# A change to a kernel

A Trainium2 kernel in Tile. Each change is traced through the code before it is run; then its result is given, and at the end why.

## The inputs

From the reference program:

~~~python
D_MODEL = 1024
BATCH = 1
SEQ = 1024
DEPTH = 2
PLE_DIM = 256
ROPE_THETA = 500000.0
MAX_POS_OFFSET = 4096
A_HEAD_DIM = 64
A_HEADS = D_MODEL // (2 * A_HEAD_DIM)
A_ROT = A_HEAD_DIM // 4
A_PATTERNS = ((128, 1), (512, 4), (2048, 16))
B_HEADS = D_MODEL // 128
B_Q_LORA = 3 * D_MODEL // 8
B_KV_LORA = D_MODEL // 4
B_NOPE = 64
B_ROPE = 32
B_V = 64
C_HEAD_DIM = 64
C_HEADS = D_MODEL // (2 * C_HEAD_DIM)
C_ROT = C_HEAD_DIM // 4
D_FF = 256 * math.ceil(8 * D_MODEL / 3 / 256)
CONV_WIDTH = 3
Q_BLOCK = 128
LN_EPS = 1e-5
RMS_EPS = 1e-6
NEG_INF = -1e30
N_AB = (DEPTH + 1) // 2
N_C = DEPTH // 2
ALPHA = (2 * DEPTH) ** 0.25
BETA = (8 * DEPTH) ** -0.25
A_WIDTH = A_HEADS * A_HEAD_DIM
AB_IN = 3 * A_WIDTH + B_Q_LORA + B_KV_LORA + B_ROPE
AB_MIX = A_WIDTH + B_HEADS * B_V
C_QK = C_HEADS * 2 * C_HEAD_DIM
C_MIX = C_HEADS * 2 * C_HEAD_DIM
kernel_name = "hybrid_dilated_mla_diff_encoder"
~~~

The reference program's inputs, by name, type and shape:

~~~text
x: float32 [1, 1024, 1024]
p: float32 [2, 1, 1024, 256]
positions: int32 [1, 1024]
ab_w_in: float32 [1, 1024, 2208]
ab_q_norm: float32 [1, 384]
ab_w_q_up: float32 [1, 384, 768]
ab_kv_norm: float32 [1, 256]
ab_w_kv_up: float32 [1, 256, 1024]
ab_w_out: float32 [1, 1024, 1024]
c_w_qkv: float32 [1, 1024, 3072]
c_lambda: float32 [1, 4, 64]
c_subln: float32 [1, 128]
c_w_out: float32 [1, 1024, 1024]
ln_mix_g: float32 [2, 1024]
ln_mix_b: float32 [2, 1024]
ffn_w_gate: float32 [2, 1024, 2816]
ffn_w_up: float32 [2, 1024, 2816]
ffn_conv_w: float32 [2, 3, 2816]
ffn_conv_b: float32 [2, 2816]
ffn_w_down: float32 [2, 2816, 1024]
ln_ffn_g: float32 [2, 1024]
ln_ffn_b: float32 [2, 1024]
ple_w_gate: float32 [2, 1024, 1024]
ple_w_proj: float32 [2, 256, 1024]
~~~

## The kernel

This version passes the check below.

~~~python
import math
from contextlib import ExitStack
import concourse.bass as bass
import concourse.tile as tile
from concourse import bass_utils, mybir
from concourse._compat import with_exitstack
F32 = mybir.dt.float32
F32R = mybir.dt.float32r
I32 = mybir.dt.int32
AF = mybir.ActivationFunctionType
ALU = mybir.AluOpType
AX = mybir.AxisListType
P = 128
NT = 8
NK = 8
NF = 22
ALPHA = 4.0 ** 0.25
LN_EPS = 1e-5
RMS_EPS = 1e-6
B_SCALE = 96.0 ** -0.5
LAM_INIT = 0.8 - 0.6 * math.exp(-0.3)
N_UNITS = 36
GRP = 2
@with_exitstack
def tile_hybrid_encoder(
    ctx: ExitStack,
    tc: tile.TileContext,
    x_in: bass.AP,
    xT_in: bass.AP,
    pT_in: bass.AP,
    pos: bass.AP,
    invf: bass.AP,
    ident_in: bass.AP,
    mask_in: bass.AP,
    w_a: bass.AP,
    w_cq: bass.AP,
    w_ckv: bass.AP,
    w_qup: bass.AP,
    w_kvup: bass.AP,
    gain_b: bass.AP,
    w_abo: bass.AP,
    w_c: bass.AP,
    lam_in: bass.AP,
    subln: bass.AP,
    w_co: bass.AP,
    ln_mg: bass.AP,
    ln_mb: bass.AP,
    ln_fg: bass.AP,
    ln_fb: bass.AP,
    w_gate: bass.AP,
    w_up: bass.AP,
    conv: bass.AP,
    w_down: bass.AP,
    w_ple: bass.AP,
    w_pp: bass.AP,
    out: bass.AP,
):
    nc = tc.nc
    cp = ctx.enter_context(tc.tile_pool(name="cp", bufs=1))
    sm = ctx.enter_context(tc.tile_pool(name="sm", bufs=6))
    up = ctx.enter_context(tc.tile_pool(name="up", bufs=N_UNITS))
    ps = ctx.enter_context(tc.tile_pool(name="ps", bufs=2, space=bass.MemoryType.PSUM))
    dr = ctx.enter_context(tc.tile_pool(name="dr", bufs=1, space=bass.MemoryType.DRAM))
    count = [0]
    def nm(s):
        count[0] += 1
        return f"{s}_{count[0]}"
    def unit(s, shape, dt=F32):
        return up.tile(shape, dt, tag="u", name=nm(s))
    def runit(s, shape):
        return unit(s, shape, F32R)
    class Region:
        def __init__(self, kb):
            self.cm = tc.tile_pool(name=nm("rg"), bufs=8 if kb == 3 else 6)
            self.pool = self.cm.__enter__()
        def tile(self, s, shape, dt=F32R):
            return self.pool.tile(shape, dt, tag="r", name=nm(s))
        def raw(self, s, shape):
            return self.pool.tile(shape, F32, tag="raw", name=nm(s), bufs=2)
        def close(self):
            self.cm.__exit__(None, None, None)
    region = [None]
    def new_region(kb):
        if region[0] is not None:
            region[0].close()
        region[0] = Region(kb)
    def rtile(s, shape, dt=F32R):
        return region[0].tile(s, shape, dt)
    def small(s, shape, dt=F32, bufs=6):
        return sm.tile(shape, dt, tag=s, name=nm(s), bufs=bufs)
    def mid1(s, shape, dt=F32, tag="nat"):
        return sm.tile(shape, dt, tag=tag, name=nm(s), bufs=3 if tag == "nat" else 2)
    def mid2(s, shape, dt=F32):
        return sm.tile(shape, dt, tag="mid2", name=nm(s), bufs=4)
    def big(s, shape, dt=F32):
        return sm.tile(shape, dt, tag="big", name=nm(s), bufs=1)
    def bank(s):
        return ps.tile([P, 512], F32, tag="b", name=nm(s), bufs=4)
    def banks2(s):
        return ps.tile([P, 1024], F32, tag="s", name=nm(s), bufs=2)
    def f32(ap):
        return ap.bitcast(F32)
    def blocks(ap):
        return ap.rearrange("p (k q) -> p k q", q=P)
    def tk(t):
        return slice((t % 4) * P, (t % 4) * P + P)
    def pool_copy(o, i):
        nc.gpsimd.tensor_scalar(o, i, 1.0, 1.0, op0=ALU.mult, op1=ALU.mult)
    def lo_part(lo, src, hi):
        nc.vector.tensor_tensor(lo, src, f32(hi), op=ALU.subtract)
    def split(raw, h, l, hi=None, lo=None):
        if hi is nc.scalar:
            nc.scalar.copy(h, raw)
        else:
            pool_copy(h, raw)
        (lo or nc.vector).tensor_tensor(l, raw, f32(h), op=ALU.subtract)
    def load_split(dram, shape, s, make=runit, hi=None, lo=None):
        r = region[0].raw(s + "r", shape)
        nc.sync.dma_start(out=r, in_=dram)
        h, l = make(s + "h", shape), make(s + "l", shape)
        split(r, h, l, hi, lo)
        return h, l
    def mm3(o, lh, ll, rh, rl, start, stop):
        nc.tensor.matmul(o, lhsT=lh, rhs=rh, start=start, stop=False)
        nc.tensor.matmul(o, lhsT=lh, rhs=rl, start=False, stop=False)
        nc.tensor.matmul(o, lhsT=ll, rhs=rh, start=False, stop=stop)
    def transpose(o, i):
        nc.tensor.transpose(o, in_=i, identity=ident)
    ident = cp.tile([P, P], F32, name="ident")
    nc.sync.dma_start(out=ident, in_=ident_in)
    ones = cp.tile([P, P], F32, name="ones")
    nc.vector.memset(ones, 1.0)
    mhalf = cp.tile([P, 1], F32, name="mhalf")
    nc.vector.memset(mhalf, -0.5)
    eps_ln = cp.tile([P, 1], F32, name="eps_ln")
    nc.vector.memset(eps_ln, LN_EPS)
    C2a = cp.tile([P, NT, 16], F32, name="C2a")
    S2a = cp.tile([P, NT, 16], F32, name="S2a")
    C2b = cp.tile([P, NT, 32], F32, name="C2b")
    S2b = cp.tile([P, NT, 32], F32, name="S2b")
    def rope_tables():
        shp = [P, NT, 24]
        post = cp.tile([P, NT], I32, name="post")
        nc.sync.dma_start(out=post, in_=pos)
        posf = cp.tile([P, NT], F32, name="posf")
        nc.vector.tensor_copy(posf, post)
        iv = cp.tile([P, 24], F32, name="iv")
        nc.sync.dma_start(out=iv, in_=invf.partition_broadcast(P))
        ang = mid1("ang", shp)
        nc.vector.tensor_tensor(
            ang, posf.unsqueeze(2).to_broadcast(shp), iv.unsqueeze(1).to_broadcast(shp), op=ALU.mult
        )
        two_pi = 2.0 * math.pi
        big_c = 12582912.0
        c1 = 6.28125
        c2 = 1.9350051879882812e-3
        c3 = two_pi - c1 - c2
        res = []
        for quarter, shift in ((0.0, 0.0), (0.25, math.pi / 2)):
            k = mid2("k", shp)
            r = mid1("r", shp)
            nc.vector.tensor_scalar(k, ang, 1.0 / two_pi, quarter, op0=ALU.mult, op1=ALU.add)
            nc.vector.tensor_scalar(k, k, big_c, None, op0=ALU.add)
            nc.vector.tensor_scalar(k, k, big_c, None, op0=ALU.subtract)
            for j, c in enumerate((c1, c2, c3)):
                nc.vector.scalar_tensor_tensor(r, k, -c, r if j else ang, op0=ALU.mult, op1=ALU.add)
            if shift:
                nc.vector.tensor_scalar(r, r, shift, None, op0=ALU.add)
            nc.vector.tensor_scalar(r, r, 3.1415925, -3.1415925, op0=ALU.min, op1=ALU.max)
            nc.scalar.activation(r, r, AF.Sin)
            res.append(r)
        sn, cs = res
        for half in range(2):
            nc.vector.tensor_copy(C2a[:, :, half * 8:half * 8 + 8], cs[:, :, 0:8])
            nc.vector.tensor_copy(C2b[:, :, half * 16:half * 16 + 16], cs[:, :, 8:24])
        nc.vector.tensor_scalar(S2a[:, :, 0:8], sn[:, :, 0:8], -1.0, None, op0=ALU.mult)
        nc.vector.tensor_copy(S2a[:, :, 8:16], sn[:, :, 0:8])
        nc.vector.tensor_scalar(S2b[:, :, 0:16], sn[:, :, 8:24], -1.0, None, op0=ALU.mult)
        nc.vector.tensor_copy(S2b[:, :, 16:32], sn[:, :, 8:24])
    def rope(src, dst, c2, s2, n, half):
        shp = [P, n, 2 * half]
        t1 = small("rope1", shp, bufs=2)
        t2 = small("rope2", shp, bufs=2)
        cb = c2.unsqueeze(1).to_broadcast(shp)
        sb = s2.unsqueeze(1).to_broadcast(shp)
        eng = nc.gpsimd
        eng.tensor_tensor(t1, src, cb, op=ALU.mult)
        eng.tensor_tensor(t2[:, :, 0:half], src[:, :, half:2 * half], sb[:, :, 0:half], op=ALU.mult)
        eng.tensor_tensor(t2[:, :, half:2 * half], src[:, :, 0:half], sb[:, :, half:2 * half], op=ALU.mult)
        if len(dst.shape) == 4:
            shp = [P, n, dst.shape[2], 2 * half]
            eng.tensor_tensor(dst, t1.unsqueeze(2).to_broadcast(shp), t2.unsqueeze(2).to_broadcast(shp), op=ALU.add)
        else:
            eng.tensor_tensor(dst, t1, t2, op=ALU.add)
    convt = cp.tile([P, 2, NF, 4], F32, name="convt")
    gain = cp.tile([P, 5], F32, name="gain")
    sub = cp.tile([P, 1], F32, name="sub")
    lam2 = cp.tile([P, 2], F32, name="lam2")
    neglam = cp.tile([P, 1], F32, name="neglam")
    def constants():
        nc.sync.dma_start(out=convt, in_=conv)
        nc.sync.dma_start(out=gain, in_=gain_b)
        nc.sync.dma_start(out=sub, in_=subln)
        nc.vector.tensor_scalar(sub, sub, 1.0 - LAM_INIT, None, op0=ALU.mult)
        lamt = mid1("lamt", [P, 4, 64])
        nc.sync.dma_start(out=lamt, in_=lam_in.partition_broadcast(P))
        for i in range(2):
            nc.vector.tensor_tensor(lamt[:, 2 * i, :], lamt[:, 2 * i, :], lamt[:, 2 * i + 1, :], op=ALU.mult)
            nc.vector.tensor_reduce(out=lam2[:, i:i + 1], in_=lamt[:, 2 * i, :], axis=AX.X, op=ALU.add)
        nc.scalar.activation(lam2, lam2, AF.Exp)
        nc.vector.tensor_tensor(neglam, lam2[:, 1:2], lam2[:, 0:1], op=ALU.subtract)
        nc.vector.tensor_scalar(neglam, neglam, LAM_INIT, None, op0=ALU.subtract)
    mix = [dr.tile([NK, P, 1024], F32, name=f"mix{i}") for i in range(2)]
    xres = dr.tile([NT, P, 1024], F32, name="xres")
    def transposed(xn, put):
        for b in range(2):
            pt = blocks(bank("xt"))
            for j in range(4):
                k = 4 * b + j
                transpose(pt[:, j, :], xn[:, k * P:(k + 1) * P])
            put(b, pt)
    class XTok:
        def __init__(self):
            self.h, self.l = [None] * NT, [None] * NT
        def put(self, t, xn):
            self.h[t] = runit("xth", [P, NK, P])
            self.l[t] = runit("xtl", [P, NK, P])
            def put(b, pt):
                h, l = self.h[t][:, 4 * b:4 * b + 4, :], self.l[t][:, 4 * b:4 * b + 4, :]
                nc.scalar.copy(h, pt)
                lo_part(l, pt, h)
            transposed(xn, put)
        def load(self, t):
            self.raw = unit("x0r", [P, NK, P])
            nc.sync.dma_start(out=self.raw, in_=xT_in[t])
        def split(self, t):
            self.h[t], self.l[t] = runit("xth", [P, NK, P]), runit("xtl", [P, NK, P])
            nc.scalar.copy(self.h[t], self.raw)
            lo_part(self.l[t], self.raw, self.h[t])
        def tok(self, k, t):
            return self.h[t][:, k, :], self.l[t][:, k, :]
    class XHalf:
        def __init__(self):
            self.h, self.l = [None] * 2, [None] * 2
        def put(self, t, xn):
            hf = t // 4
            if t % 4 == 0:
                self.h[hf] = [runit("xhh", [P, 2, 512]) for _ in range(4)]
                self.l[hf] = [runit("xhl", [P, 2, 512]) for _ in range(4)]
            def put(b, pt):
                for j in range(2):
                    h = self.h[hf][2 * b + j][:, :, tk(t)]
                    l = self.l[hf][2 * b + j][:, :, tk(t)]
                    nc.scalar.copy(h, pt[:, 2 * j:2 * j + 2, :])
                    lo_part(l, pt[:, 2 * j:2 * j + 2, :], h)
            transposed(xn, put)
        def half(self, k, hf):
            return self.h[hf][k // 2][:, k % 2, :], self.l[hf][k // 2][:, k % 2, :]
    class PT:
        def __init__(self):
            self.h = [runit("pth", [P, 4, 256]) for _ in range(2)]
            self.l = [runit("ptl", [P, 4, 256]) for _ in range(2)]
        def put(self, t, pr):
            sl = slice((t % 2) * P, (t % 2) * P + P)
            def put(b, pt):
                nc.scalar.copy(self.h[b][:, :, sl], pt)
                lo_part(self.l[b][:, :, sl], pt, self.h[b][:, :, sl])
            transposed(pr, put)
        def at(self, k):
            return self.h[k // 4][:, k % 4, :], self.l[k // 4][:, k % 4, :]
    def exp_rows(dst, s, negmax, l):
        nc.scalar.activation(dst, s, AF.Exp, bias=negmax, scale=1.0, accum_out=l)
    def av_pair(vat, odd, pt, oT, q4):
        po = bank("av")[:, 0:256]
        for k in range(NK):
            h, l = pt.at(k)
            nc.tensor.matmul(po, lhsT=vat(k), rhs=h, start=k == 0, stop=False)
            nc.tensor.matmul(po, lhsT=vat(k), rhs=l, start=False, stop=k == NK - 1)
        m, c = (slice(64, 128), slice(0, 64)) if odd else (slice(0, 64), slice(64, 128))
        tmp = mid1("avt", [P, 256], tag="avt")
        nc.scalar.copy(tmp[m, :], po[c, :])
        nc.vector.tensor_tensor(oT[m, q4 * 256:q4 * 256 + 256], po[m, :], tmp[m, :], op=ALU.add)
    def pipeline(items, fill):
        n = len(items)
        items[0].prep()
        items[1].prep()
        items[0].a()
        pending = None
        for i in range(n):
            if i + 2 < n:
                items[i + 2].prep()
            if i + 1 < n:
                items[i + 1].a()
            fill(i)
            if pending is not None:
                pending.c()
                pending = None
            items[i].b()
            if items[i].t % 2 == 1:
                pending = items[i]
        pending.c()
    def spread(steps, first, last):
        n = max(1, last - first + 1)
        state = [0]
        def fill(i):
            want = len(steps) if i >= last else (max(0, i - first + 1) * len(steps)) // n
            while state[0] < want:
                steps[state[0]]()
                state[0] += 1
        return fill
    class Block64:
        def __init__(self, xt, wdram, is_a):
            self.xt, self.wdram, self.is_a = xt, wdram, is_a
            self.ks, self.v, self.q = [None] * 2, [None] * 2, None
            self.nat = {}
            self.qt = {}
        def load(self):
            self.w = [load_split(self.wdram[:, 2 * i:2 * i + 2, :], [P, 2, 384], "w", rtile, lo=nc.gpsimd) for i in range(4)]
        def steps(self):
            out = []
            for t in range(NT):
                out.append(lambda t=t: self.project(t))
            out.append(lambda: self.keys(NT - 2))
            out.append(lambda: self.keys(NT - 1))
            return out
        def project(self, t):
            hf = t // 4
            if t % 4 == 0:
                self.ks[hf] = runit("ks", [P, 2, 512])
                self.v[hf] = runit("v", [P, 4, 256])
                if hf == 0:
                    self.q = unit("q", [P, NT, 2, 64])
            pp = bank("pp")
            for k in range(NK):
                xh, xl = self.xt.tok(k, t)
                wh, wl = self.w[k // 2]
                mm3(pp[:, 0:384], xh, xl, wh[:, k % 2, :], wl[:, k % 2, :], k == 0, k == NK - 1)
            if t > 1:
                self.keys(t - 2)
            nat = mid1("nat", [P, 4, 64])
            nc.scalar.copy(nat, pp[:, 0:256].rearrange("p (j d) -> p j d", j=4))
            vt = self.v[hf][:, t % 4, :]
            if self.is_a:
                psv = pp[:, 256:384].rearrange("p (j d) -> p j d", j=2)
                vh = vt.rearrange("p (b d) -> p b d", d=64)[:, 0::3, :]
                vl = vt[:, 64:192].rearrange("p (b d) -> p b d", d=64)
            else:
                psv, vh, vl = pp[:, 256:384], vt[:, 0:128], vt[:, 128:256]
            nc.scalar.copy(vh, psv)
            lo_part(vl, psv, vh)
            rope(nat[:, :, 0:16], nat[:, :, 0:16], C2a[:, t, :], S2a[:, t, :], 4, 8)
            pool_copy(self.q[:, t], nat[:, 0:2, :])
            self.nat[t] = nat
        def keys(self, t):
            nat = self.nat.pop(t)
            pt = bank("kt")[:, 0:P]
            transpose(pt, nat[:, 2:4, :].rearrange("p j d -> p (j d)"))
            for j in range(2):
                h, l = (slice(0, 64), slice(64, 128)) if j == 0 else (slice(64, 128), slice(0, 64))
                ks = self.ks[t // 4][:, j, tk(t)]
                nc.scalar.copy(ks[h], pt[h])
                lo_part(ks[l], pt[h], ks[h])
        def query(self, t, js):
            n = len(js)
            q2 = mid1("q2", [P, n, 2, 64], tag="q2")
            pool_copy(q2, self.q[:, t, js[0]:js[0] + n, :].unsqueeze(2).to_broadcast([P, n, 2, 64]))
            pt = blocks(bank("qt"))
            for i in range(n):
                transpose(pt[:, i, :], q2[:, i].rearrange("p a d -> p (a d)"))
            qt = mid2("qt", [P, 2, n, P], F32R)
            nc.scalar.activation(qt[:, 0], pt[:, 0:n, :], AF.Copy, scale=0.125)
            nc.vector.scalar_tensor_tensor(qt[:, 1], pt[:, 0:n, :], 0.125, f32(qt[:, 0]), op0=ALU.mult, op1=ALU.subtract)
            return qt
        def scores(self, qt, i, j):
            s = banks2("s")
            for kh in range(2):
                for hl in range(2):
                    nc.tensor.matmul(s[:, kh * 512:kh * 512 + 512], lhsT=qt[:, hl, i, :], rhs=self.ks[kh][:, j, :],
                                     start=hl == 0, stop=hl == 1)
            return s
    class ItemA:
        def __init__(self, blk, j, t, mask, st):
            self.blk, self.j, self.t, self.mask, self.st = blk, j, t, mask, st
        def prep(self):
            self.qt = self.blk.query(self.t, [self.j])
        def a(self):
            s = self.blk.scores(self.qt, 0, self.j)
            nmx, l, mx, r = (small(x, [P, 1]) for x in ("nmx", "l", "mx", "r"))
            off = 896 - P * self.t
            e = unit("e", [P, 1024])
            nc.vector.tensor_tensor_reduce(out=e, in0=s, in1=self.mask[:, off:off + 1024], scale=1.0, scalar=-3e38,
                                           op0=ALU.add, op1=ALU.max, accum_out=mx)
            nc.vector.tensor_scalar(nmx, mx, -1.0, None, op0=ALU.mult)
            exp_rows(e, e, nmx, l)
            nc.vector.reciprocal(r, l)
            nc.gpsimd.tensor_scalar(e, e, r, 1.0, op0=ALU.mult, op1=ALU.mult)
            self.e = e
        def b(self):
            if self.t % 2 == 0:
                self.st["pt"] = PT()
            self.st["pt"].put(self.t, self.e)
            self.pt = self.st["pt"]
        def c(self):
            if self.j == 0 and self.t == 1:
                self.st["oT"] = unit("oT", [P, 1024])
            oT = self.st["oT"]
            av_pair(lambda k: self.blk.v[k // 4][:, k % 4, self.j * P:(self.j + 1) * P], self.j == 1, self.pt, oT,
                    self.t // 2)
            if self.j == 1 and self.t == NT - 1:
                self.st["sink"](oT)
    class BlockB:
        def __init__(self, cT, group, pair):
            self.cT, self.g, self.pr = cT, group, pair
            self.k = [None] * 2
            self.v = [None] * 2
            self.nat = {}
        def steps(self):
            out = []
            if self.pr % 2 == 0:
                out += [self.g.load] + [lambda t=t: self.g.project(t) for t in range(NT)]
            out.append(self.load)
            out += [lambda t=t: self.project(t) for t in range(NT)]
            out.append(lambda: self.keys(NT - 1))
            return out
        def load(self):
            self.w = self.cT.gain_split(w_kvup[self.pr], [P, 2, 256], 3, "wk")
        def project(self, t):
            hf = t // 4
            if t % 4 == 0:
                self.k[hf] = (runit("kh", [96, 2, 512]), runit("kl", [96, 2, 512]))
                self.v[hf] = runit("v", [P, 4, 256])
            pk = bank("pk")
            for k in range(2):
                ch, cl = self.cT.tok(3 + k, t)
                mm3(pk[:, 0:256], ch, cl, self.w[k][0], self.w[k][1], k == 0, k == 1)
            if t:
                self.keys(t - 1)
            rkv = self.cT.rkv[:, t:t + 1]
            nat = mid1("natk", [P, 2, 96])
            nc.scalar.activation(nat[:, :, 0:64], pk[:, 0:128].rearrange("p (j d) -> p j d", j=2), AF.Copy, scale=rkv)
            pool_copy(nat[:, :, 64:96], self.cT.kpe[:, t, :].unsqueeze(1).to_broadcast([P, 2, 32]))
            psv = pk[:, 128:256].rearrange("p (j d) -> p j d", j=2)
            vt = self.v[hf][:, t % 4, :]
            vh = vt.rearrange("p (b d) -> p b d", d=64)[:, 0::3, :]
            vl = vt[:, 64:192].rearrange("p (b d) -> p b d", d=64)
            nc.scalar.activation(vh, psv, AF.Copy, scale=rkv)
            nc.vector.scalar_tensor_tensor(vl, psv, rkv, f32(vh), op0=ALU.mult, op1=ALU.subtract)
            self.nat[t] = nat
        def keys(self, t):
            nat = self.nat.pop(t)
            pt = blocks(bank("kt"))
            for j in range(2):
                transpose(pt[0:96, j, :], nat[:, j, :])
            h, l = (x[:, :, tk(t)] for x in self.k[t // 4])
            nc.scalar.copy(h, pt[0:96, 0:2, :])
            lo_part(l, pt[0:96, 0:2, :], h)
    class GroupB:
        def __init__(self, cT, g):
            self.cT, self.g = cT, g
            self.q = [None] * 4
        def load(self):
            self.w = (self.cT.gain_split(w_qup[self.g, :, 0:2, :], [P, 2, 384], 0, "wq")
                      + self.cT.gain_split(w_qup[self.g, :, 2:3, :], [P, 1, 384], 2, "wq"))
        def project(self, t):
            if t % 2 == 0:
                self.q[t // 2] = unit("q", [P, 2, 4, 96])
            pq = bank("pq")
            for k in range(3):
                ch, cl = self.cT.tok(k, t)
                mm3(pq[:, 0:384], ch, cl, self.w[k][0], self.w[k][1], k == 0, k == 2)
            q = self.q[t // 2][:, t % 2]
            nc.scalar.activation(q, pq[:, 0:384].rearrange("p (h d) -> p h d", h=4), AF.Copy,
                                 scale=self.cT.rq[:, t:t + 1])
            rope(q[:, :, 64:96], q[:, :, 64:96], C2b[:, t, :], S2b[:, t, :], 4, 16)
    class ItemB:
        def __init__(self, blk, j, t, st):
            self.blk, self.j, self.t, self.st = blk, j, t, st
        def prep(self):
            t = self.t
            pt = bank("qt")[0:96, 0:P]
            transpose(pt, self.blk.g.q[t // 2][:, t % 2, 2 * (self.blk.pr % 2) + self.j, :])
            qt = mid2("qt", [96, 2, P], F32R)
            nc.scalar.copy(qt[:, 0], pt)
            lo_part(qt[:, 1], pt, qt[:, 0])
            self.qt = qt
        def a(self):
            s = banks2("s")
            for kh in range(2):
                h, l = self.blk.k[kh]
                mm3(s[:, kh * 512:kh * 512 + 512], self.qt[:, 0], self.qt[:, 1], h[:, self.j, :], l[:, self.j, :],
                    True, True)
            nmx, l, r = (small(x, [P, 1]) for x in ("nmx", "l", "r"))
            nc.vector.tensor_reduce(out=nmx, in_=s, axis=AX.X, op=ALU.max, negate=True)
            e = unit("e", [P, 1024])
            exp_rows(e, s, nmx, l)
            nc.vector.reciprocal(r, l)
            nc.gpsimd.tensor_scalar(e, e, r, 1.0, op0=ALU.mult, op1=ALU.mult)
            self.e = e
        b = ItemA.b
        c = ItemA.c
    class Latent:
        def __init__(self, xt):
            self.xt = xt
            self.rq = cp.tile([P, NT], F32, name="rq")
            self.rkv = cp.tile([P, NT], F32, name="rkv")
            self.kpe = region[0].pool.tile([P, NT, 32], F32, tag="kpe", name="kpe", bufs=1)
            self.cq, self.ckv = [None] * 4, [None] * 2
            self.late = None
        def gain_split(self, dram, shape, k0, s):
            r = region[0].raw(s + "r", shape)
            nc.sync.dma_start(out=r, in_=dram)
            h, l = rtile(s + "h", shape), rtile(s + "l", shape)
            for k in range(shape[1]):
                gk = gain[:, k0 + k:k0 + k + 1]
                nc.gpsimd.tensor_scalar(h[:, k, :], r[:, k, :], gk, 1.0, op0=ALU.mult, op1=ALU.mult)
                nc.vector.scalar_tensor_tensor(l[:, k, :], r[:, k, :], gk, f32(h[:, k, :]), op0=ALU.mult, op1=ALU.subtract)
            return [(h[:, k, :], l[:, k, :]) for k in range(shape[1])]
        def tok(self, k, t):
            if k < 3:
                return tuple(x[:, t % 2, k, :] for x in self.cq[t // 2])
            return tuple(x[:, t % 4, k - 3, :] for x in self.ckv[t // 4])
        def load(self, n, dram):
            self.w = [load_split(dram[:, 2 * i:2 * i + 2, :], [P, 2, n], "wb", rtile) for i in range(4)]
        def steps(self):
            out = [lambda: self.load(384, w_cq)]
            out += [lambda t=t: self.project(t, 384) for t in range(NT)]
            out += [lambda: self.load(288, w_ckv)]
            out += [lambda t=t: self.project(t, 288) for t in range(NT)]
            out += [self.turn]
            return out
        def project(self, t, n):
            isq = n == 384
            width, kk = (384, 3) if isq else (256, 2)
            per = 2 if isq else 4
            store = self.cq if isq else self.ckv
            if t % per == 0:
                store[t // per] = (runit("ch", [P, per, kk, P]), runit("cl", [P, per, kk, P]))
            pp = bank("pb")
            for k in range(NK):
                xh, xl = self.xt.tok(k, t)
                wh, wl = self.w[k // 2]
                mm3(pp[:, 0:n], xh, xl, wh[:, k % 2, :], wl[:, k % 2, :], k == 0, k == NK - 1)
            self.turn()
            nb = mid2("nb", [P, 384])
            ss = small("ss", [P, 1])
            nc.scalar.copy(nb[:, 0:n], pp[:, 0:n])
            junk = mid2("junk", [P, 384])
            nc.scalar.activation(junk[:, 0:width], nb[:, 0:width], AF.Square, accum_out=ss)
            nc.gpsimd.tensor_scalar(ss, ss, 1.0 / width, RMS_EPS, op0=ALU.mult, op1=ALU.add)
            if isq:
                nc.gpsimd.tensor_tensor(ss, ss, mhalf, op=ALU.pow)
                nc.gpsimd.tensor_scalar(self.rq[:, t:t + 1], ss, B_SCALE, 1.0, op0=ALU.mult, op1=ALU.mult)
            else:
                nc.gpsimd.tensor_tensor(self.rkv[:, t:t + 1], ss, mhalf, op=ALU.pow)
                rope(nb[:, 256:288].unsqueeze(1), self.kpe[:, t:t + 1, :], C2b[:, t, :], S2b[:, t, :], 1, 16)
            self.late = nb, kk, [x[:, t % per] for x in store[t // per]]
        def turn(self):
            if self.late is None:
                return
            nb, kk, (h, l) = self.late
            self.late = None
            pt = blocks(bank("ct"))
            for j in range(kk):
                transpose(pt[:, j, :], nb[:, j * P:(j + 1) * P])
            nc.scalar.copy(h, pt[:, 0:kk, :])
            lo_part(l, pt[:, 0:kk, :], h)
    class ItemC:
        def __init__(self, blk, t, st):
            self.blk, self.t, self.st = blk, t, st
        def prep(self):
            self.qt = self.blk.query(self.t, [0, 1])
        def a(self):
            l = small("l2", [P, 2])
            es = []
            for j in range(2):
                s = self.blk.scores(self.qt, j, j)
                nmx = small("nmx", [P, 1])
                nc.vector.tensor_reduce(out=nmx, in_=s, axis=AX.X, op=ALU.max, negate=True)
                e = unit("e", [P, 1024])
                exp_rows(e, s, nmx, l[:, j:j + 1])
                es.append(e)
            r = small("r2", [P, 2])
            nc.vector.reciprocal(r, l)
            nc.vector.tensor_tensor(r[:, 1:2], r[:, 1:2], neglam, op=ALU.mult)
            nc.gpsimd.tensor_scalar(es[0], es[0], r[:, 0:1], 1.0, op0=ALU.mult, op1=ALU.mult)
            nc.vector.scalar_tensor_tensor(es[0], es[1], r[:, 1:2], es[0], op0=ALU.mult, op1=ALU.add)
            self.e = es[0]
        b = ItemA.b
        def c(self):
            oT = self.st["oT"]
            po = bank("av")[:, 0:256]
            for k in range(NK):
                h, l = self.pt.at(k)
                vk = self.blk.v[k // 4][:, k % 4, :]
                mm3(po, vk[:, 0:128], vk[:, 128:256], h, l, k == 0, k == NK - 1)
            q4 = self.t // 2
            nc.scalar.copy(oT[:, q4 * 256:q4 * 256 + 256], po)
            if self.t == NT - 1:
                self.st["sink"](oT)
    class LN:
        def __init__(self, g, b):
            gb = big("lngb", [P, 2, 1024])
            self.g, self.b = gb[:, 0, :], gb[:, 1, :]
            nc.sync.dma_start(out=self.g, in_=g.partition_broadcast(P))
            nc.sync.dma_start(out=self.b, in_=b.partition_broadcast(P))
        def __call__(self, x, last=False):
            st = small("st", [P, 2, 6], bufs=3)
            mv = small("mv", [P, 2], bufs=3)
            rs = small("rs", [P, 1], bufs=3)
            for i in range(2):
                nc.vector.bn_stats(out=st[:, i, :], in_=x[:, i * 512:i * 512 + 512])
            nc.vector.bn_aggr(out=mv, in_=st)
            nc.gpsimd.tensor_scalar(rs, mv[:, 1:2], 1.0, LN_EPS, op0=ALU.mult, op1=ALU.add)
            nc.gpsimd.tensor_tensor(rs, rs, mhalf, op=ALU.pow)
            nc.vector.tensor_scalar(x, x, mv[:, 0:1], rs, op0=ALU.subtract, op1=ALU.mult)
            nc.vector.tensor_tensor(x, x, self.g, op=ALU.mult)
            (nc.vector if last else nc.gpsimd).tensor_tensor(x, x, self.b, op=ALU.add)
    def out_weights(wdram):
        w = []
        return w, [lambda: new_region(4)] + [
            lambda k=k: w.append(load_split(wdram[k], [P, 1024], "wo", rtile if k < 3 else runit)) for k in range(NK)]
    def mixer_ab(xt):
        mask = big("mask", [P, 1920])
        st = {}
        last = {}
        def sink(i):
            def f(oT):
                if i < 7:
                    nc.sync.dma_start(out=mix[0][i], in_=oT)
                last["oT"] = oT
            return f
        ablk = [Block64(xt, w_a[i], True) for i in range(4)]
        new_region(3)
        xt.load(0)
        ablk[0].load()
        for t in range(NT):
            if t:
                xt.load(t)
            if t == 1:
                constants()
            if t == 5:
                nc.sync.dma_start(out=mask, in_=mask_in)
            xt.split(t)
            ablk[0].project(t)
        ablk[0].keys(NT - 2)
        ablk[0].keys(NT - 1)
        cT = Latent(xt)
        grp = [GroupB(cT, g) for g in range(2)]
        bblk = [BlockB(cT, grp[i // 2], i) for i in range(4)]
        items, fills = [], []
        for i in range(4):
            sti = {"sink": sink(i)}
            items += [ItemA(ablk[i], j, t, mask, sti) for j in range(2) for t in range(NT)]
            if i < 3:
                fills.append(spread([ablk[i + 1].load] + ablk[i + 1].steps(), 16 * i, 16 * i + 13))
            else:
                fills.append(spread(cT.steps() + bblk[0].steps(), 16 * i, 16 * i + 13))
        for i in range(4):
            sti = {"sink": sink(4 + i)}
            items += [ItemB(bblk[i], j, t, sti) for j in range(2) for t in range(NT)]
            if i < 3:
                fills.append(spread(bblk[i + 1].steps(), 64 + 16 * i, 64 + 16 * i + 13))
            else:
                w, steps = out_weights(w_abo)
                fills.append(spread(steps, 64 + 16 * i, 64 + 16 * i + 14))
        pipeline(items, lambda i: fills[i // 16](i))
        return w, last["oT"]
    def mixer_c(xt):
        new_region(3)
        oT2 = big("oT2", [P, 2, 1024])
        last = {}
        def sink(i):
            def f(oT):
                if i < 7:
                    nc.sync.dma_start(out=mix[1][i], in_=oT)
                last["oT"] = oT
            return f
        blk = [Block64(xt, w_c[i], False) for i in range(8)]
        blk[0].load()
        for f in blk[0].steps():
            f()
        items, fills = [], []
        for i in range(8):
            sti = {"sink": sink(i), "oT": oT2[:, i % 2, :] if i < 7 else unit("oT", [P, 1024])}
            items += [ItemC(blk[i], t, sti) for t in range(NT)]
            if i < 7:
                fills.append(spread([blk[i + 1].load] + blk[i + 1].steps(), 8 * i, 8 * i + 6))
            else:
                w, steps = out_weights(w_co)
                fills.append(spread(steps, 8 * i, 8 * i + 6))
        pipeline(items, lambda i: fills[i // 8](i))
        return w, last["oT"]
    def out_proj(i, w, oT, xsrc, xt):
        ln = LN(ln_mg[i], ln_mb[i])
        xns, m = [], {}
        def load(t):
            if t == NT:
                return
            mr = region[0].raw("mr", [P, NK, P])
            nc.sync.dma_start(out=mr[:, 0:7, :], in_=mix[i].rearrange("k p q -> p k q")[:, 0:7, t * P:(t + 1) * P])
            nc.scalar.copy(mr[:, 7, :], oT[:, t * P:(t + 1) * P])
            if i == 1:
                for a, b in ((0, 4), (4, 7), (7, 8)):
                    sq = mid2("sq", [P, b - a, P])
                    nc.scalar.activation(sq, mr[:, a:b], AF.Square)
                    pss = blocks(bank("ss"))[:, 0:b - a, :]
                    nc.tensor.matmul(pss, lhsT=ones, rhs=sq, start=True, stop=True)
                    nc.scalar.activation(sq, pss, AF.Ln, bias=eps_ln, scale=1.0 / 128)
                    nc.scalar.activation(sq, sq, AF.Exp, scale=-0.5)
                    nc.vector.scalar_tensor_tensor(mr[:, a:b], mr[:, a:b], sub, sq, op0=ALU.mult, op1=ALU.mult)
            mh, ml = runit("mh", [P, NK, P]), runit("ml", [P, NK, P])
            for a, b in ((0, 7), (7, 8)):
                split(mr[:, a:b], mh[:, a:b], ml[:, a:b])
            m[t] = mh, ml
        def linear(t):
            mh, ml = m.pop(t)
            xr = unit("xn", [P, 1024])
            nc.sync.dma_start(out=xr, in_=xsrc[t])
            for n in range(2):
                sl = slice(512 * n, 512 * n + 512)
                po = bank("po")
                for k in range(NK):
                    mm3(po, mh[:, k, :], ml[:, k, :], w[k][0][:, sl], w[k][1][:, sl], k == 0, k == NK - 1)
                nc.vector.scalar_tensor_tensor(xr[:, sl], xr[:, sl], ALPHA, po, op0=ALU.mult, op1=ALU.add)
            xns.append(xr)
        load(0)
        for t in range(NT):
            load(t + 1)
            linear(t)
            if t:
                xt.put(t - 1, xns[t - 1])
            ln(xns[t], t == NT - 1)
        return xns, lambda: xt.put(NT - 1, xns[NT - 1])
    def ffn(i, xt, xns, late, prefetch):
        w = {}
        def load(m):
            if m < 2 * NF:
                w[m] = load_split((w_gate, w_up)[m % 2][i, m // 2], [P, NK, P], "wf", rtile)
        def linear(m, dst):
            wh, wl = w.pop(m)
            for hf in range(2):
                if m == 0 and hf == 1:
                    late()
                for k in range(NK):
                    xh, xl = xt.half(k, hf)
                    mm3(dst[:, hf * 512:hf * 512 + 512], wh[:, k, :], wl[:, k, :], xh, xl, k == 0, k == NK - 1)
        def down(group, first):
            for t in range(NT):
                for n in range(2):
                    sl = slice(512 * n, 512 * n + 512)
                    po = bank("pd")
                    for a, (gh, gl, wd) in enumerate(group):
                        mm3(po, gh[:, t * P:(t + 1) * P], gl[:, t * P:(t + 1) * P], wd[0][:, sl], wd[1][:, sl],
                            a == 0, a == len(group) - 1)
                    if first:
                        nc.vector.scalar_tensor_tensor(xns[t][:, sl], xns[t][:, sl], ALPHA, po,
                                                       op0=ALU.mult, op1=ALU.add)
                    else:
                        nc.vector.tensor_tensor(xns[t][:, sl], xns[t][:, sl], po, op=ALU.add)
        load(0)
        load(1)
        group, ready = [], None
        c2 = big("c", [P, 2, 1024])
        done = 0
        for f in range(NF):
            load(2 * f + 2)
            pa = banks2("pa")
            linear(2 * f, pa)
            if ready is not None:
                down(ready, done == 0)
                done += 1
                ready = None
            c = c2[:, f % 2, :]
            cw = convt[:, i, f, :]
            nc.scalar.activation(c, pa, AF.Identity, bias=cw[:, 3:4], scale=cw[:, 1:2])
            nc.vector.scalar_tensor_tensor(c[:, 1:1024], pa[:, 0:1023], cw[:, 0:1], c[:, 1:1024],
                                           op0=ALU.mult, op1=ALU.add)
            nc.vector.scalar_tensor_tensor(c[:, 0:1023], pa[:, 1:1024], cw[:, 2:3], c[:, 0:1023],
                                           op0=ALU.mult, op1=ALU.add)
            load(2 * f + 3)
            pu = banks2("pu")
            linear(2 * f + 1, pu)
            wd = load_split(w_down[i, f], [P, 1024], "wd")
            nc.scalar.activation(c, c, AF.Gelu_apprx_tanh)
            nc.vector.tensor_tensor(c, c, pu, op=ALU.mult)
            gh, gl = runit("gh", [P, 1024]), runit("gl", [P, 1024])
            nc.scalar.copy(gh, c)
            lo_part(gl, c, gh)
            group.append((gh, gl, wd))
            if len(group) == GRP or f == NF - 1:
                ready, group = group, []
        prefetch()
        down(ready, False)
    def ple_weights(i):
        w, wp = [], []
        def load():
            for k in range(2):
                wp.append(load_split(w_pp[i, k], [P, 1024], "wp", rtile, nc.scalar, nc.gpsimd))
            for k in range(NK):
                w.append(load_split(w_ple[i, k], [P, 1024], "wg", rtile if k < 1 else runit, nc.scalar,
                                    nc.gpsimd if k % 2 else nc.vector))
        return w, wp, load
    def ple(i, w, wp, xns, sink):
        ln = LN(ln_fg[i], ln_fb[i])
        st = {}
        def norm(t):
            if t == NT:
                return
            pr = mid1("pr", [P, 2, P])
            nc.sync.dma_start(out=pr, in_=pT_in[i, :, :, t * P:(t + 1) * P])
            prh, prl = mid1("prh", [P, 2, P], F32R, "q2"), mid1("prl", [P, 2, P], F32R, "avt")
            split(pr, prh, prl)
            ln(xns[t], t == 0)
            st[t] = prh, prl
        def turn(t):
            if t == NT:
                return
            tt = XTok()
            tt.put(t, xns[t])
            st[t] += (tt,)
        def linear(t):
            prh, prl, tt = st.pop(t)
            xn = xns[t]
            sg = unit("sg", [P, 1024])
            for n in range(2):
                sl = slice(512 * n, 512 * n + 512)
                pe = bank("pe")
                for k in range(2):
                    mm3(pe, prh[:, k, :], prl[:, k, :], wp[k][0][:, sl], wp[k][1][:, sl], k == 0, k == 1)
                pg = bank("pg")
                for k in range(NK):
                    xh, xl = tt.tok(k, t)
                    mm3(pg, xh, xl, w[k][0][:, sl], w[k][1][:, sl], k == 0, k == NK - 1)
                nc.scalar.activation(sg[:, sl], pg, AF.Sigmoid)
                nc.vector.tensor_tensor(sg[:, sl], sg[:, sl], pe, op=ALU.mult)
                nc.gpsimd.tensor_tensor(xn[:, sl], xn[:, sl], sg[:, sl], op=ALU.add)
        norm(0)
        turn(0)
        for t in range(NT):
            norm(t + 1)
            linear(t)
            turn(t + 1)
            if t:
                sink(t - 1, xns[t - 1])
        sink(NT - 1, xns[NT - 1])
    xt = XTok()
    rope_tables()
    for i in range(2):
        if i == 0:
            w, oT = mixer_ab(xt)
        else:
            tc.keep_in_program_order(nc.scalar.preload_act_table_set("natural_log_exp_and_others"))
            w, oT = mixer_c(xt)
        xh = XHalf()
        xns, late = out_proj(i, w, oT, x_in if i == 0 else xres, xh)
        w, wp, load = ple_weights(i)
        ffn(i, xh, xns, late, load)
        if i == 0:
            xt = XTok()
            def sink(t, xn):
                nc.sync.dma_start(out=xres[t], in_=xn)
                xt.put(t, xn)
        else:
            def sink(t, xn):
                nc.sync.dma_start(out=out[t], in_=xn)
        ple(i, w, wp, xns, sink)
    region[0].close()
_INVF_A = [1.0, 0.193922758102417, 0.03760603070259094, 0.00729266507551074, 0.001414213445968926,
           0.00027424818836152554, 5.3182957344688475e-05, 1.0313385246263351e-05]
_INVF_B = [1.0, 0.44036662578582764, 0.193922758102417, 0.08539710193872452, 0.03760603070259094,
           0.016560440883040428, 0.00729266507551074, 0.0032114461064338684, 0.001414213445968926,
           0.0006227724370546639, 0.00027424818836152554, 0.00012076974235242233, 5.3182957344688475e-05,
           2.3419997887685895e-05, 1.0313385246263351e-05, 4.541670477919979e-06]
def _layout(inputs):
    import numpy as np
    g = {k: np.asarray(v) for k, v in inputs.items()}
    a = {}
    x = g["x"][0]
    a["x"] = x.reshape(8, 128, 1024)
    a["xT"] = x.reshape(8, 128, 8, 128).transpose(0, 3, 2, 1)
    a["pT"] = g["p"][:, 0].transpose(0, 2, 1).reshape(2, 2, 128, 1024).transpose(0, 2, 1, 3)
    a["pos"] = g["positions"][0].reshape(8, 128).T
    a["invf"] = np.array(_INVF_A + _INVF_B, np.float32)
    a["ident"] = np.eye(128, dtype=np.float32)
    d = np.arange(1920)[None, :] - 896 - np.arange(128)[:, None]
    cnt = ((abs(d) <= 64).astype(int) + ((abs(d) <= 256) & (d % 4 == 0)) + ((abs(d) <= 1024) & (d % 16 == 0)))
    a["mask"] = np.where(cnt > 0, np.log(np.maximum(cnt, 1)), -1e30).astype(np.float32)
    def ktiles(w):
        return w.reshape(-1, 128, w.shape[-1])
    wi = g["ab_w_in"][0]
    blocks = []
    for pr in range(4):
        s = slice(128 * pr, 128 * pr + 128)
        blocks.append(np.concatenate([wi[:, 0:512][:, s], wi[:, 512:1024][:, s], wi[:, 1024:1536][:, s]], 1))
    a["w_a"] = np.stack([ktiles(b).transpose(1, 0, 2) for b in blocks])
    a["w_cq"] = ktiles(wi[:, 1536:1920]).transpose(1, 0, 2)
    a["w_ckv"] = ktiles(wi[:, 1920:2208]).transpose(1, 0, 2)
    a["w_qup"] = g["ab_w_q_up"][0].reshape(3, 128, 2, 384).transpose(2, 1, 0, 3)
    kv = g["ab_w_kv_up"][0].reshape(2, 128, 4, 2, 2, 64).transpose(2, 1, 0, 4, 3, 5)
    a["w_kvup"] = kv.reshape(4, 128, 2, 256)
    a["gain_b"] = np.concatenate([g["ab_q_norm"][0].reshape(3, 128), g["ab_kv_norm"][0].reshape(2, 128)]).T
    a["w_abo"] = ktiles(g["ab_w_out"][0])
    wc = g["c_w_qkv"][0]
    a["w_c"] = np.stack([
        ktiles(np.concatenate([wc[:, o + 128 * h:o + 128 * h + 128] for o in (0, 1024, 2048)], 1)).transpose(1, 0, 2)
        for h in range(8)])
    a["lam"] = g["c_lambda"][0]
    a["subln"] = g["c_subln"][0].reshape(128, 1)
    a["w_co"] = ktiles(g["c_w_out"][0])
    for n, k in (("ln_mg", "ln_mix_g"), ("ln_mb", "ln_mix_b"), ("ln_fg", "ln_ffn_g"), ("ln_fb", "ln_ffn_b")):
        a[n] = g[k]
    for n, k in (("w_gate", "ffn_w_gate"), ("w_up", "ffn_w_up")):
        a[n] = g[k].reshape(2, 8, 128, 22, 128).transpose(0, 3, 2, 1, 4)
    cw = np.concatenate([g["ffn_conv_w"], g["ffn_conv_b"][:, None, :]], 1)
    a["conv"] = cw.reshape(2, 4, 22, 128).transpose(3, 0, 2, 1)
    a["w_down"] = g["ffn_w_down"].reshape(2, 22, 128, 1024)
    a["w_ple"] = g["ple_w_gate"].reshape(2, 8, 128, 1024)
    a["w_pp"] = g["ple_w_proj"].reshape(2, 2, 128, 1024)
    return {k: np.ascontiguousarray(v) for k, v in a.items()}
def kernel(**inputs):
    import concourse.bacc as _bacc
    import concourse.tile as _tile
    from concourse import mybir as _mybir
    from concourse.bass_utils import run_bass_kernel_spmd as _run
    nc = _bacc.Bacc("TRN2", target_bir_lowering=False, num_devices=1)
    arrays, args = {}, []
    for name, a in _layout(inputs).items():
        arrays[f"in_{name}_dram"] = a
        args.append(nc.dram_tensor(f"in_{name}_dram", a.shape, _mybir.dt.from_np(a.dtype), kind="ExternalInput").ap())
    args.append(nc.dram_tensor("out_0_dram", (8, 128, 1024), F32, kind="ExternalOutput").ap())
    with _tile.TileContext(nc) as tc:
        tile_hybrid_encoder(tc, *args)
    r = _run(nc, [arrays], core_ids=[0])
    return r.results[0]["out_0_dram"].reshape(1, 1024, 1024)
~~~

## The check

Each version is built for the chip and then run in the instruction-level simulator with its race detector on. The run must end, and the outputs must be finite and agree with the reference within bounds. A version can fail by a data race, a semaphore race, a deadlock, NaN or inf, wrong values, a read of memory that it has not written, or a refusal by the build. The simulator fills memory that was never written with NaN and refuses most reads of bytes that still belong to an earlier tile. Tile gives a tile its slot at its first write; tiles of one tag take their slots in the order in which the code first writes them, while other ready work may be reordered; a deadlock over slots is found when the kernel is built.

## Change 1, to the kernel above

~~~diff
--- before.py
+++ after.py
@@ -280,34 +280,39 @@
         tmp = mid1("avt", [P, 256], tag="avt")
         nc.scalar.copy(tmp[m, :], po[c, :])
         nc.vector.tensor_tensor(oT[m, q4 * 256:q4 * 256 + 256], po[m, :], tmp[m, :], op=ALU.add)
-    def pipeline(items, fill):
+    class Plan:
+        def __init__(self):
+            self.at = {}
+        def add(self, slot, place, *steps):
+            self.at.setdefault((slot, place), []).extend(steps)
+        def spread(self, steps, first, last):
+            n = last - first + 1
+            for j, step in enumerate(steps):
+                self.add(first + j * n // len(steps), "mid", step)
+        def run(self, slot, place):
+            for step in self.at.get((slot, place), ()):
+                step()
+    def pipeline(items, plan):
         n = len(items)
         items[0].prep()
         items[1].prep()
         items[0].a()
         pending = None
         for i in range(n):
+            plan.run(i, "first")
             if i + 2 < n:
                 items[i + 2].prep()
             if i + 1 < n:
                 items[i + 1].a()
-            fill(i)
+            plan.run(i, "mid")
             if pending is not None:
                 pending.c()
                 pending = None
             items[i].b()
             if items[i].t % 2 == 1:
                 pending = items[i]
+            plan.run(i, "last")
         pending.c()
-    def spread(steps, first, last):
-        n = max(1, last - first + 1)
-        state = [0]
-        def fill(i):
-            want = len(steps) if i >= last else (max(0, i - first + 1) * len(steps)) // n
-            while state[0] < want:
-                steps[state[0]]()
-                state[0] += 1
-        return fill
     class Block64:
         def __init__(self, xt, wdram, is_a):
             self.xt, self.wdram, self.is_a = xt, wdram, is_a
@@ -315,14 +320,14 @@
             self.nat = {}
             self.qt = {}
         def load(self):
-            self.w = [load_split(self.wdram[:, 2 * i:2 * i + 2, :], [P, 2, 384], "w", rtile, lo=nc.gpsimd) for i in range(4)]
-        def steps(self):
-            out = []
+            self.w = [load_split(self.wdram[:, 2 * i:2 * i + 2, :], [P, 2, 384], "w", rtile,
+                                 nc.gpsimd if i % 2 else nc.scalar, nc.vector) for i in range(4)]
+        def plan(self, plan, slot, per):
+            plan.add(slot - 1, "mid", self.load)
             for t in range(NT):
-                out.append(lambda t=t: self.project(t))
-            out.append(lambda: self.keys(NT - 2))
-            out.append(lambda: self.keys(NT - 1))
-            return out
+                plan.add(slot + per * t, "last" if t == 0 else "mid", lambda t=t: self.project(t))
+            plan.add(slot + per * (NT - 1), "mid", lambda: self.keys(NT - 2))
+            plan.add(slot + per * (NT - 1), "last", lambda: self.keys(NT - 1))
         def project(self, t):
             hf = t // 4
             if t % 4 == 0:
@@ -647,23 +652,25 @@
         cT = Latent(xt)
         grp = [GroupB(cT, g) for g in range(2)]
         bblk = [BlockB(cT, grp[i // 2], i) for i in range(4)]
-        items, fills = [], []
+        items, plan = [], Plan()
         for i in range(4):
             sti = {"sink": sink(i)}
             items += [ItemA(ablk[i], j, t, mask, sti) for j in range(2) for t in range(NT)]
             if i < 3:
-                fills.append(spread([ablk[i + 1].load] + ablk[i + 1].steps(), 16 * i, 16 * i + 13))
+                ablk[i + 1].plan(plan, 16 * i - 1, 2)
             else:
-                fills.append(spread(cT.steps() + bblk[0].steps(), 16 * i, 16 * i + 13))
+                plan.spread(cT.steps() + bblk[0].steps(), 16 * i, 16 * i + 13)
         for i in range(4):
             sti = {"sink": sink(4 + i)}
             items += [ItemB(bblk[i], j, t, sti) for j in range(2) for t in range(NT)]
             if i < 3:
-                fills.append(spread(bblk[i + 1].steps(), 64 + 16 * i, 64 + 16 * i + 13))
+                plan.spread(bblk[i + 1].steps(), 64 + 16 * i, 64 + 16 * i + 13)
             else:
                 w, steps = out_weights(w_abo)
-                fills.append(spread(steps, 64 + 16 * i, 64 + 16 * i + 14))
-        pipeline(items, lambda i: fills[i // 16](i))
+                plan.spread(steps, 64 + 16 * i, 64 + 16 * i + 14)
+        ablk[1].load()
+        ablk[1].project(0)
+        pipeline(items, plan)
         return w, last["oT"]
     def mixer_c(xt):
         new_region(3)
@@ -677,18 +684,22 @@
             return f
         blk = [Block64(xt, w_c[i], False) for i in range(8)]
         blk[0].load()
-        for f in blk[0].steps():
-            f()
-        items, fills = [], []
+        for t in range(NT):
+            blk[0].project(t)
+        blk[0].keys(NT - 2)
+        blk[0].keys(NT - 1)
+        items, plan = [], Plan()
         for i in range(8):
             sti = {"sink": sink(i), "oT": oT2[:, i % 2, :] if i < 7 else unit("oT", [P, 1024])}
             items += [ItemC(blk[i], t, sti) for t in range(NT)]
             if i < 7:
-                fills.append(spread([blk[i + 1].load] + blk[i + 1].steps(), 8 * i, 8 * i + 6))
+                blk[i + 1].plan(plan, 8 * i - 1, 1)
             else:
                 w, steps = out_weights(w_co)
-                fills.append(spread(steps, 8 * i, 8 * i + 6))
-        pipeline(items, lambda i: fills[i // 8](i))
+                plan.spread(steps, 8 * i, 8 * i + 6)
+        blk[1].load()
+        blk[1].project(0)
+        pipeline(items, plan)
         return w, last["oT"]
     def out_proj(i, w, oT, xsrc, xt):
         ln = LN(ln_mg[i], ln_mb[i])
~~~

### Trace

1. The diff in order.
 - `Plan` holds lists keyed by (slot, place). `Plan.spread` puts step j at `first + j*n//len(steps)`, and the old `spread` goes.
 - `pipeline` runs "first", "mid" and "last". "mid" is where `fill(i)` stood, and "last" follows `items[i].b()`.
 - `Block64.load` alternates the high half between ScalarE (i even) and GpSimd (i odd), with the low half on VectorE. It touches tags `raw` (2) and `r` (8).
 - `Block64.plan` replaces `steps` and touches `u` (36), `nat` (3), `r` and PSUM tag `b` (4).
 - `mixer_ab` and `mixer_c` use the plans and call `load()` and `project(0)` of block 1 before the pipeline.
 - `mixer_c` writes out the steps of block 0.

2. Are steps dropped at negative slots? For `ablk[1].plan(plan, -1, 2)`, load goes to (-2, mid) and project(0) to (-1, last), and neither runs. project(1) sits at slot 1, project(7) at 13. `ablk[1].load()` and `ablk[1].project(0)` supply exactly the two lost steps. For `blk[1].plan(plan, -1, 1)`, the lost ones are again load at -2 and project(0) at -1, while project(1) is at slot 0. The two manual calls cover those.

3. Are keys ready before scores? `project(t)` calls `keys(t - 2)` for t = 2..7, giving keys 0..5. In AB, keys(6) runs at 13 mid after project(7), since it is added later to that list, and keys(7) at 13 last. `a(16)` runs in iteration 15. In C, keys(7) of block i+1 runs at 8i+6 last, and `a(8i+8)` runs in iteration 8i+7. That is one iteration of margin.

4. Does prep read unwritten `q`? In C, `prep(8i+8)` runs in iteration 8i+6 ahead of project(7), but it reads only `self.q[:, 0]`. project(0) wrote that at 8i-1 last, or by hand for block 1. `prep(8i+9)` comes one iteration later and needs only t = 1. In AB, prep(16) is in iteration 14, after all projects at 13.

5. Weight slots, tag `r`: one load takes all 8. In AB, block 2 loads at 14 and block 1's project(7) is at 13. In C, block i+2's load falls on 8i+6 mid, the same list as block i+1's project(7). The loop adds block i+1 first, so the order is project(7), keys(6), load. No reader of the old weights remains, and `self.w` belongs to each block. The raw tag has 2 slots, and each raw tile is read by its split before the third is needed.

6. Engine operands of the load: positional arguments match `(dram, shape, s, make, hi, lo)`. `hi=nc.gpsimd` takes the `pool_copy` branch, and `hi=nc.scalar` takes `nc.scalar.copy`. All operands are in SBUF. The low half subtracts whatever high half was stored, so the pair still represents the raw weight.

7. Tag `nat`: in project(t), keys(t-2) pops before the new tile, leaving t-1 and t live. In C, keys(7) at 8i+6 last precedes project(0) at 8i+7 last. At most 2 of 3 are live.

8. Unit slots in AB before the latent phase. At slot 15 last: xt 16, block 0's `v` 2 (c(15) runs in iteration 16), block 1 5, block 2 3, PT 4, e(16) 1, oT 1, which is 32. At slot 23, block 2's second `ks` and `v` arrive: 16+5+5+4+2+1 = 33.

9. Latent phase: `cT.steps()` has 19, `bblk[0].steps()` 19, so 38 steps over 48..61, step j at 48 + 14j//38. Slot 48 gets j = 0..2, 49 gets 3..5, 50 gets 6..8, 51 gets 9 and 10, 52 gets 11..13. The old cumulative counts were 2, 5, 8, 10, 13; the new ones are 3, 6, 9, 11, 14. Does this one-step lead exceed 36 units?
 - Slot 48 mid: xt 16, block 3 5, block 2's `v` 2, PT 4, e 2, oT 1, plus cq[0] 2, is 32.
 - Slot 49 mid: project 4's turn belongs to project 3, so cq is 4: 16+5+4+2+4 = 31.
 - Slot 50 mid: project 7's turn writes project 6's result, so cq is 8: 16+5+4+2+8 = 35. In c(49), the matmuls finish with PT before oT's first write: 31+1 = 32. In b(50), the four PT tiles bring 36, with e(50) dead after its transposes: 35.
 - Iteration 51, `a(52)`: e(52) brings 36 exactly.
 - Slot 51 mid: project(0, 288) reads xt 0 for the last time, giving 34, and its turn fills the existing cq[3].
 - Slot 52: b(51) left 33, e(53) makes 34; project(1, 288) frees two more before its turn writes ckv[0]. The count then falls.
 The peak is 36 of 36, and every request is met by readers earlier in program order.

10. Remaining latent and B phases. Near slot 61: block 3 5, cq 8, ckv 4, group q 4, keys 4, v 2, PT 4, e 2, oT 1 = 34. For block 1 of B: 8+4+4+6+6+4+2+1 = 35. At slot 80 mid, with bblk[0]'s `v` still pending, 31, then 32 with the new q; cq is freed pair by pair as group 1 projects.

11. Last steps of each spread: 38 steps end at 48 + 518//38 = 61; 10 steps end at 64 + 126//10 = 76; 19 steps end at 80 + 252//19 = 93. Each precedes the prep two iterations before the next block.

12. Region closing: `new_region(4)` now runs at 112 mid; `bblk[3]` has projected by 108 and its last keys step is there too, so `kpe` and the wk tiles have no later reader. In C it runs at 56 mid, after block 7's project(7) at 54. Output weights use 6 `r` tiles (k < 3) of 6 and 10 units. Steps end at 125 and 62, so `w` is full on return.

13. Units in C: at 8i+7 last, 16 + v 2 + 5 + 3 + PT 4 + e 1 = 31. The next `a` adds two: 33. With both blocks full: 16+5+5+4+1+2 = 33 at most. The last unit oT appears after xt is free.

14. PSUM and `mid2`: a project holds `pp` plus the `kt` bank, 2 of 4; tag `s` is untouched. In the latent phase qt(i+2), nb and junk make 3 of 4. The new "last" place adds no bank held across it.

15. Weighing: no step is lost or doubled, no read moves ahead of its write, and operands are legal. The riskiest access is the write of e(52) in iteration 51, which takes the 36th unit. It is closed by c(49), which ends the previous PT before b(50) makes the new one. The forecast is a pass, with slot deadlock as the leftover risk.

Verdict before the run: it passes the check (chance of passing: 90 in 100).

### Result

The version passed the check.

## Why change 1 passed

A near version read memory that it had not written, or went out of bounds:

~~~text
RuntimeError: Attempt to read data for sbuf tensor ks_272_1219 (id: 228) accessed memory that's potentially conflicting with
  - pth_292_1319 (line 69, id: 241)
~~~

From that version to this one:

~~~diff
--- before.py
+++ after.py
@@ -658,5 +658,5 @@
             items += [ItemA(ablk[i], j, t, mask, sti) for j in range(2) for t in range(NT)]
             if i < 3:
-                ablk[i + 1].plan(plan, max(1, 16 * i - 1), 2)
+                ablk[i + 1].plan(plan, 16 * i - 1, 2)
             else:
                 plan.spread(cT.steps() + bblk[0].steps(), 16 * i, 16 * i + 13)
@@ -669,4 +669,6 @@
                 w, steps = out_weights(w_abo)
                 plan.spread(steps, 64 + 16 * i, 64 + 16 * i + 14)
+        ablk[1].load()
+        ablk[1].project(0)
         pipeline(items, plan)
         return w, last["oT"]
~~~

It could most easily have broken in `mixer_ab`, where `items[i + 1].a()` stands ahead of `plan.run(i, "mid")`: `a(16)`, in iteration 15, reads every key column of both of block 1's `ks` tiles, for j = 0. With `ablk[i + 1].plan(plan, 16 * i - 1, 2)`, block 1's `project(7)` is at slot 13 mid, `keys(6)` follows it there, and `keys(7)` is at 13 last. The load and `project(0)` fall at slots -2 and -1, which never run; `ablk[1].load()` and `ablk[1].project(0)` replace them.

The near version's `max(1, 16 * i - 1)` starts block 1 at slot 1. `project(7)`, with `keys(5)` inside it, and `keys(6)` then stand at 15 mid and `keys(7)` at 15 last, all after `a(16)`. Three of the four column groups of `ks[1]` are unwritten at that read.

Counting the `nm` calls of the near version puts `ks_272` at block 1's `project(4)`, slot 9, and `pth_292` at `b(10)`. That `ks` is first written by `keys(4)` at slot 13, after `c(11)` ended `pth_292` in iteration 12. A slot given at first write explains the message: likely `ks_272` took that freed slot, and its unwritten columns still held `pth_292`'s bytes. The rule that decides it is the check's, on bytes of an earlier tile, applied to the code's order.

On a chip. No chip run of this version is shown, and a pass in the simulator leaves that open.

The trace in hindsight. The forecast was right. Steps 2 and 3 decided it: lost steps restored by hand, and keys(7) at 13 last before a(16) in 15.

Step 8 is false: "At slot 23, block 2's second ks and v arrive". Only `v` is first written at 23; `ks[1]` is first written by `keys(4)` in `project(6)`, slot 27. Its "block 2 3" at slot 15 is 2, so 31, not 32; at slot 23 the total is 32, not 33.

Step 13 is false in the same way: its "31" is 30 and "The next `a` adds two: 33" is 32.

The peak of 36 in step 9 recounts correctly. The result settles the slot deadlock doubt. Step 15 ranked e(52) riskiest; the near run shows the key deadline broke.

To carry over. When steps are moved to fixed pipeline slots, place each producer's last write against the exact position of the first consumer, which may stand before the "mid" steps of its iteration, and check that steps given negative slots are issued by hand. Count a tile's slot from its first write, not from its `tile()` call.
